# A change to a kernel

A Trainium2 kernel in Tile. Each change is traced through the code before it is run; then its result is given, and at the end why.

## The inputs

From the reference program:

~~~python
D_MODEL = 2048
BATCH = 1
SEQ = 256
DEPTH = 2
DIFF_HEADS = 8
DIFF_HEAD_DIM = 64
DIFF_WIDTH = DIFF_HEADS * 2 * DIFF_HEAD_DIM
PARTIAL_ROPE_DIM = DIFF_HEAD_DIM // 4
MLA_HEADS = 8
MLA_Q_RANK = 512
MLA_KV_RANK = 256
MLA_NOPE_DIM = 128
MLA_ROPE_DIM = 64
MLA_V_DIM = 128
MLA_WIDTH = MLA_HEADS * MLA_V_DIM
IN_SIZES = (DIFF_WIDTH, DIFF_WIDTH, DIFF_WIDTH, MLA_Q_RANK, MLA_KV_RANK, MLA_ROPE_DIM, D_MODEL, D_MODEL)
IN_COLS = 3 * DIFF_WIDTH + MLA_Q_RANK + MLA_KV_RANK + MLA_ROPE_DIM + 2 * D_MODEL
D_FF = -((-8 * D_MODEL) // (3 * 256)) * 256
PLE_DIM = 256
ROPE_THETA = 500000.0
Q_BLOCK = 128
NORM_EPS = 1e-6
SUBLN_EPS = 1e-5
kernel_name = 'hybrid_diffattn_mla_gated_encoder'
_drawn_inputs = setup_inputs
def setup_inputs(seed: int = 0) -> dict:
    key = jax.random.key(seed)
    ks = iter(jax.random.split(key, 32))
    f32 = jnp.float32
    def w(shape, fan_in):
        return jax.random.normal(next(ks), shape, f32) * (fan_in ** -0.5)
    def gain(shape):
        return 1.0 + 0.02 * jax.random.normal(next(ks), shape, f32)
    x = jax.random.normal(next(ks), (BATCH, SEQ, D_MODEL), f32)
    p = jax.random.normal(next(ks), (DEPTH, BATCH, SEQ, PLE_DIM), f32)
    offsets = jax.random.randint(next(ks), (BATCH, 1), 0, SEQ, dtype=jnp.int32)
    positions = jnp.arange(SEQ, dtype=jnp.int32)[None, :] + offsets
    return {
        'x': x,
        'p': p,
        'positions': positions,
        'g_mix': gain((DEPTH, D_MODEL)),
        'w_in': w((DEPTH, D_MODEL, IN_COLS), D_MODEL),
        'lambda_q1': 0.1 * jax.random.normal(next(ks), (DEPTH, DIFF_HEAD_DIM), f32),
        'lambda_k1': 0.1 * jax.random.normal(next(ks), (DEPTH, DIFF_HEAD_DIM), f32),
        'lambda_q2': 0.1 * jax.random.normal(next(ks), (DEPTH, DIFF_HEAD_DIM), f32),
        'lambda_k2': 0.1 * jax.random.normal(next(ks), (DEPTH, DIFF_HEAD_DIM), f32),
        'g_subln': gain((DEPTH, 2 * DIFF_HEAD_DIM)),
        'g_q_latent': gain((DEPTH, MLA_Q_RANK)),
        'w_q_up': w((DEPTH, MLA_Q_RANK, MLA_HEADS * (MLA_NOPE_DIM + MLA_ROPE_DIM)), MLA_Q_RANK),
        'g_kv_latent': gain((DEPTH, MLA_KV_RANK)),
        'w_kv_up': w((DEPTH, MLA_KV_RANK, MLA_HEADS * (MLA_NOPE_DIM + MLA_V_DIM)), MLA_KV_RANK),
        'w_branch_diff': w((DEPTH, DIFF_WIDTH, D_MODEL), DIFF_WIDTH),
        'w_branch_mla': w((DEPTH, MLA_WIDTH, D_MODEL), MLA_WIDTH),
        'w_out': w((DEPTH, D_MODEL, D_MODEL), D_MODEL),
        'g_ffn': gain((DEPTH, D_MODEL)),
        'w_gate_up': w((DEPTH, D_MODEL, 2 * D_FF), D_MODEL),
        'w_down': w((DEPTH, D_FF, D_MODEL), D_FF),
        'w_ple_in': w((DEPTH, PLE_DIM, D_MODEL), PLE_DIM),
        'g_ple': gain((DEPTH, D_MODEL)),
        'w_ple_gate': w((DEPTH, D_MODEL, D_MODEL), D_MODEL),
        'g_final': gain((D_MODEL,)),
    }
def setup_inputs(seed=0):
    import zlib
    import numpy as np
    out = dict(_drawn_inputs(seed))
    spreads = {}
    factors = {'g_mix': 3.196,
     'g_subln': 5.048,
     'g_q_latent': 8.0,
     'g_kv_latent': 8.0,
     'g_ffn': 3.364,
     'g_ple': 153.422,
     'g_final': 23.891}
    for name, (base, spread) in spreads.items():
        noise = np.random.default_rng([zlib.crc32(name.encode()), seed]).standard_normal(out[name].shape)
        drawn = base * np.exp(spread * noise) if base else spread * noise
        out[name] = jnp.asarray(drawn.astype(out[name].dtype))
    for name, factor in factors.items():
        out[name] = (out[name] * factor).astype(out[name].dtype)
    return out
~~~

## The kernel

This version passes the check below.

~~~python
import itertools
import math
from contextlib import ExitStack
import numpy as np
import concourse.bass as bass
import concourse.tile as tile
from concourse import mybir
from concourse._compat import with_exitstack
from concourse.masks import make_identity
F32 = mybir.dt.float32
F32R = mybir.dt.float32r
I32 = mybir.dt.int32
AF = mybir.ActivationFunctionType
ALU = mybir.AluOpType
AX = mybir.AxisListType
P = 128
T = 256
DM = 2048
NC = DM // P
DEPTH = 2
DH = 8
MH = 8
QR = 512
KVR = 256
DFF = 5632
NF = DFF // P
PLE = 256
THETA = 500000.0
EPS = 1e-6
SUB_EPS = 1e-5
MLA_SCALE = (128 + 64) ** -0.5
FF_PARTS = ((0, 14), (14, 28), (28, 44))
PT = 8
W_BUFS = 4
WARM = 8
BOTH = 6
PAD = 96 - 64 - 8
STEP = 48
FIRST = 7
NO_SYNC = mybir.DependencyInfo(mybir.DependencyClass.NoSync, mybir.DependencyReason.DATA)
TWO_PI = 2.0 * math.pi
C1 = 6.28125
C2 = float(np.float32(math.floor((TWO_PI - C1) * 2.0**20) / 2.0**20))
C3 = float(np.float32(TWO_PI - C1 - C2))
ROUND = 12582912.0
PI_IN = float(np.nextafter(np.float32(math.pi), np.float32(0)))
@with_exitstack
def encoder(ctx, tc, x, p, positions, cols, lams, wq, wk, wv, wcq, wckv, wkr, wga, wgb,
            w_q_up, w_kn, w_v, w_bd, w_bm, w_out, w_gate, w_up, w_down, w_pin, w_pg, rope_c, out):
    nc = tc.nc
    V, A, PE = nc.vector, nc.scalar, nc.tensor
    PSUM = bass.MemoryType.PSUM
    pool = lambda name, bufs=1, **k: ctx.enter_context(tc.tile_pool(name=name, bufs=bufs, **k))
    const = pool("const")
    wts = pool("wts")
    tmp = pool("tmp")
    stat = pool("stat")
    ps_mm = pool("ps_mm", 4, space=PSUM)
    ps_s = pool("ps_s", 2, space=PSUM)
    ps_at = pool("ps_at", 2, space=PSUM)
    def scratch(tag, bufs, n=T):
        return tmp.tile([P, n], F32, tag=tag, name=tag, bufs=bufs)
    def bank(ps=ps_at, tag="at", name="at", shape=(P, 2 * T)):
        return ps.tile(list(shape), F32, tag=tag, name=name)
    def tt(o, a, b, op):
        return V.tensor_tensor(out=o, in0=a, in1=b, op=op)
    def stt(o, a, s, b, op0, op1):
        return V.scalar_tensor_tensor(out=o, in0=a, scalar=s, in1=b, op0=op0, op1=op1)
    def ts(o, a, s1, s2, op0, op1=ALU.bypass):
        return V.tensor_scalar(out=o, in0=a, scalar1=s1, scalar2=s2, op0=op0, op1=op1)
    ua = [const.tile([P, 2 * T], F32R, name=f"ua{j}") for j in range(NC)]
    ub = [const.tile([P, 2 * T], F32R, name=f"ub{j}") for j in range(NC)]
    def slot(name):
        return lambda j, dt=F32: const.tile([P, 2, T], dt, tag=f"{name}{j}", name=f"{name}{j}")
    fa, fb, fc = slot("fa"), slot("fb"), slot("fc")
    def operand(t):
        return t.rearrange("p c t -> p (c t)")
    xT = const.tile([P, NC, T], F32, name="xT")
    gcol = const.tile([P, cols.shape[1] + PAD], F32, name="gcol")[:, : cols.shape[1]]
    rc = const.tile([P, rope_c.shape[1]], F32, name="rc")
    nc.scalar.dma_start(gcol, cols)
    off = {}
    at = 0
    for name, n in COLS:
        off[name] = at
        at += n
    def g(name, i=0):
        return gcol[:, off[name] + i : off[name] + i + 1]
    ident = const.tile([P, P], F32, name="ident")
    make_identity(nc, ident)
    ones_r = const.tile([P, P], F32R, name="ones")
    ones = ones_r.bitcast(F32)
    V.memset(ones, 1.0)
    times = const.tile([P, 6], F32, name="times")
    for k in range(6):
        nc.gpsimd.memset(times[:, k : k + 1], 64.0 * 0.25 ** (k % 3) * (EPS if k > 2 else 1.0 / DM))
    halves = rc[:, 4 : 4 + P]
    aside = [fa(j) for j in range(5)]
    posi = aside[0][:, 0, :].bitcast(I32)
    posf = aside[0][:, 1, :]
    def tables():
        V.tensor_copy(posf, posi)
        got = []
        for i, name in enumerate("pm"):
            ang, k, r, a = (aside[j + i][:, m, :] for j in (1, 3) for m in range(2))
            ts(ang, posf, rc[:, 2 * i : 2 * i + 1], None, ALU.mult)
            ts(k, ang, 1.0 / TWO_PI, ROUND, ALU.mult, ALU.add)
            ts(k, k, ROUND, None, ALU.subtract)
            stt(r, k, -C1, ang, ALU.mult, ALU.add)
            stt(r, k, -C2, r, ALU.mult, ALU.add)
            stt(r, k, -C3, r, ALU.mult, ALU.add)
            ts(r, r, PI_IN, -PI_IN, ALU.min, ALU.max)
            stt(a, r, -1.0, r, ALU.mult, ALU.min)
            ts(a, a, math.pi / 2, None, ALU.add)
            cs = const.tile([P, T], F32, name="cos_" + name)
            sn = const.tile([P, T], F32, name="sin_" + name)
            A.activation(cs, a, AF.Sin)
            A.activation(sn, r, AF.Sin)
            ts(sn, sn, rc[:, 2 * i + 1 : 2 * i + 2], None, ALU.mult)
            got += [cs, sn]
        return got
    neg_lam = const.tile([P, DEPTH], F32, name="neg_lam")
    gsub = const.tile([P, DEPTH], F32, name="gsub")
    lam_s = const.tile([P, DEPTH, 2], F32, name="lam_s")
    lam_in = tmp.tile([P, 2, T], F32, tag="E", name="lam_in", bufs=2).rearrange("p l (f d) -> p l f d", f=4)
    def small_loads():
        for o, i in (
            (rc, rope_c),
            (posi, positions.to_broadcast([P, T])),
            (lam_in, lams.to_broadcast([P, DEPTH * 256]).rearrange("p (l f d) -> p l f d", l=DEPTH, f=4)),
        ):
            tc.keep_in_program_order(nc.sync.dma_start(o, i))
    def lambdas():
        prs = fb(2)
        for i in range(DEPTH):
            lam_init = 0.8 - 0.6 * math.exp(-0.3 * i)
            pr = prs[:, i, :128].rearrange("p (f d) -> p f d", f=2)
            tt(pr, lam_in[:, i, 0:2, :], lam_in[:, i, 2:4, :], ALU.mult)
            V.tensor_reduce(out=lam_s[:, i, :], in_=pr, axis=AX.X, op=ALU.add)
            A.activation(lam_s[:, i, :], lam_s[:, i, :], AF.Exp)
            tt(neg_lam[:, i : i + 1], lam_s[:, i, 1:2], lam_s[:, i, 0:1], ALU.subtract)
            ts(neg_lam[:, i : i + 1], neg_lam[:, i : i + 1], -lam_init, None, ALU.add)
            ts(gsub[:, i : i + 1], g("g_subln", i), 1.0 - lam_init, None, ALU.mult)
    def piece(src, n, high=0, low=0):
        w = wts.tile([P, PT * P], F32, tag="w32", name="w32", bufs=W_BUFS)
        lo = wts.tile([P, PT * P + 64], F32R, tag="wlo", name="wlo", bufs=3)[:, low : low + PT * P]
        if not step:
            step.append(wts.tile([P, STEP], F32, tag="step", name="step", bufs=1))
            nc.gpsimd.memset(step[0], 0.0)
        hi = wts.tile([P, PT * P + 64], F32R, tag="whi", name="whi", bufs=3)[:, high : high + PT * P]
        m = n * P
        dst = w[:, :m]
        if len(src.shape) == 3:
            dst = dst.rearrange("p (a b) -> p a b", a=src.shape[1])
        nc.sync.dma_start(dst, src)
        last_split[:] = A.activation(hi[:, :m], w[:, :m], AF.Copy), tt(lo[:, :m], w[:, :m], hi[:, :m].bitcast(F32), ALU.subtract)
        if chores:
            with after_splits():
                chores.pop(0)()
        return hi, lo
    def squared(c):
        for j in range(c // 2, c // 2 + 2):
            sq0.append(fb(j))
            A.activation(sq0[j], xT[:, 2 * j : 2 * j + 2, :], AF.Square)
            if j:
                tt(sq0[0], sq0[0], sq0[j], ALU.add)
    last_split, last_mm, chores, sq0, step = [], [], [], [], []
    def after_splits():
        stack = ExitStack()
        for i in last_split:
            stack.enter_context(tc.issue_after(i.ins))
        return stack
    def emit(acc, hi, lo, at, us, first, last, inside=None):
        for j, u in enumerate(us):
            s, start, stop = slice((at + j) * P, (at + j + 1) * P), first and j == 0, last and j == len(us) - 1
            lead = PE.matmul(acc, hi[:, s], u, start=start, stop=False)
            if inside and inside[0] == j:
                with tc.issue_after(lead.ins):
                    inside[1]()
            rest = PE.matmul(acc[:, T:], lo[:, s], u[:, :T], start=False, stop=stop)
            if inside and inside[0] == j:
                tc.keep_in_program_order(rest)
    def product(src, us, inside=None):
        acc = bank(ps_mm, "mm", "mm")
        n = len(us)
        for a in range(0, n, PT):
            m = min(PT, n - a)
            hi, lo = piece(src[:, a * P : (a + m) * P], m)
            emit(acc, hi, lo, 0, us[a : a + m], a == 0, a + m == n, inside and (inside[0] - a, inside[1]))
        return acc
    def pair(src, us):
        n = len(us)
        hi, lo = piece(src.rearrange("n p m -> p n m"), 2 * n)
        for j in range(2):
            acc = bank(ps_mm, "mm", "mm")
            emit(acc, hi, lo, j * n, us, True, True)
            yield acc
    def joined(acc, o=None):
        t = scratch("join", 3)
        A.activation(t, acc[:, T:], AF.Copy)
        o = scratch("a", 4) if o is None else o
        tt(o, acc[:, :T], t, ALU.add)
        return o
    def split(u, src, gain=None):
        hi, lo = u[:, :T], u[:, T:]
        if gain is None:
            return A.activation(hi, src, AF.Copy), tt(lo, src, hi.bitcast(F32), ALU.subtract)
        return A.activation(hi, src, AF.Copy, scale=gain), stt(lo, src, gain, hi.bitcast(F32), ALU.mult, ALU.subtract)
    def rsqrt(src, n, eps, width):
        v, y, a = (stat.tile([P, 2 * DH], F32, tag="r" + s, name="r" + s, bufs=2)[:, :width] for s in "vya")
        ts(v, src, 1.0 / n, eps, ALU.mult, ALU.add)
        ts(y.bitcast(I32), v.bitcast(I32), -0.5, 1597463007.0, ALU.mult, ALU.add)
        for _ in range(3):
            stt(a, y, -0.5, y, ALU.mult, ALU.mult)
            tt(a, a, v, ALU.mult)
            stt(y, a, 1.5, y, ALU.add, ALU.mult)
        return y
    def rsqrt_column(src, y, tag):
        c = stat.tile([P, 3], F32, tag="c" + tag, name="c" + tag, bufs=1)
        h = stat.tile([P, 1], F32, tag="h" + tag, name="h" + tag, bufs=1)
        yield stt(c, times[:, :3], src, times[:, 3:], ALU.mult, ALU.add)
        yield ts(y.bitcast(I32), c[:, 0:1].bitcast(I32), -0.5, 1597463007.0 - 2.0**31, ALU.mult, ALU.add)
        for k in range(3):
            yield stt(h, y, c[:, k : k + 1], y, ALU.mult, ALU.mult)
            yield stt(y, h, -3.0, y, ALU.add, ALU.mult)
    def square_into(acc, src, first):
        if first:
            A.activation(acc, src, AF.Square)
        else:
            sq = scratch("sq", 2)
            A.activation(sq, src, AF.Square)
            tt(acc, acc, sq, ALU.add)
    def in_parts(sums):
        u = stat.tile([P, 2 * T], F32R, tag="sums", name="sums", bufs=1)
        split(u, sums)
        return u
    def row_norm(u):
        s = bank()
        for j in range(2):
            PE.matmul(s[:, :T], ones_r, u[:, j * T : (j + 1) * T], start=j == 0, stop=j == 1)
        v, a = (scratch("sh", 2) for _ in range(2))
        y = stat.tile([P, T], F32, tag="row", name="row", bufs=2)
        ts(v, s[:, :T], 1.0 / DM, EPS, ALU.mult, ALU.add)
        ts(y.bitcast(I32), v.bitcast(I32), -0.5, 1597463007.0, ALU.mult, ALU.add)
        for _ in range(3):
            stt(a, y, -0.5, y, ALU.mult, ALU.mult)
            tt(a, a, v, ALU.mult)
            stt(y, a, 1.5, y, ALU.add, ALU.mult)
        return y
    def column(row):
        t = scratch("sh", 2)
        c = stat.tile([P, 2], F32, tag="rcol", name="rcol", bufs=1)
        for b in range(2):
            tt(t[:, b * P : (b + 1) * P], row[:, b * P : (b + 1) * P], ident, ALU.mult)
        V.tensor_reduce(out=c, in_=t.rearrange("p (b t) -> p b t", b=2), axis=AX.X, op=ALU.add)
        return c
    def norm(sums, n):
        s = bank()
        for j, a in enumerate(sums):
            for b in range(2):
                PE.matmul(s[:, b : b + 1], a[:, b * P : (b + 1) * P], ones[:, 0:1], start=j + b == 0, stop=j + b == len(sums))
        return rsqrt(s[:, 0:2], n, EPS, 2)
    def spread(col, copied=True):
        s = bank()
        for b in range(2):
            PE.matmul(s[:, b * P : (b + 1) * P], col[:, b : b + 1].to_broadcast([P, P]), ident, start=b == 0, stop=b == 1)
        if not copied:
            return s[:, :T]
        row = stat.tile([P, T], F32, tag="row", name="row", bufs=2)
        A.activation(row, s[:, :T], AF.Copy)
        return row
    def normed(sums, *products):
        rows, parts = [], in_parts(sums)
        inside = (13, lambda: rows.append(row_norm(parts))), None, None
        got = [joined(product(w, us, inside=i)) for (w, us), i in zip(products, inside)]
        return rows[0], got
    def squares():
        return stat.tile([P, T], F32, tag="ssq", name="ssq", bufs=2)
    def stream(us, gain):
        acc = squares()
        def add(c):
            split(us[c], xT[:, c, :], g(gain, c))
            square_into(acc, xT[:, c, :], c == 0)
        return acc, add
    def accumulate(n, acc):
        tt(xT[:, n, :], xT[:, n, :], acc[:, :T], ALU.add)
        tt(xT[:, n, :], xT[:, n, :], acc[:, T:], ALU.add)
    krs = [const.tile([P, 2 * T], F32R, name=f"kr{j}") for j in range(2)]
    for t in krs:
        nc.gpsimd.memset(t.bitcast(F32), 0.0)
    def rotated(a, c_, s_, o=None):
        if o is None:
            r = bank()[:, :T]
            PE.matmul(r, halves, a, start=True, stop=True)
        else:
            r = a
        t = scratch("sh", 2)
        V.stream_shuffle(t, r, SWAP16)
        tt(t, t, s_, ALU.mult)
        tt(a, r, c_, ALU.mult)
        tt(a, a, t, ALU.add)
        if o is None:
            for j, t in enumerate(krs):
                split(t[64 * j : 64 * j + 64], a[64 * j : 64 * j + 64])
        else:
            split(o, a)
    def narrow(src, us):
        acc = bank(ps_mm, "mm", "mm")
        w = wts.tile([P, PT * P], F32, tag="w32", name="w32", bufs=W_BUFS)
        nc.sync.dma_start(w, src)
        w = w.rearrange("p (c m) -> p c m", m=64)
        for a in range(0, NC, PT):
            both = wts.tile([P, PT * P + 64], F32R, tag="whi", name="whi", bufs=3)[:, : PT * P]
            hi, lo = (both.rearrange("p (c f m) -> p c f m", f=2, m=64)[:, :, f, :] for f in range(2))
            part = w[:, a : a + PT, :]
            A.activation(hi, part, AF.Copy)
            tt(lo, part, hi.bitcast(F32), ALU.subtract)
            for j in range(PT):
                PE.matmul(acc, both[:, j * P : (j + 1) * P], us[a + j], start=a + j == 0, stop=a + j == NC - 1)
        return acc
    def three(q, k):
        return [(q[:, :T], k[:, T:]), (q[:, T:], k[:, :T]), (q[:, :T], k[:, :T])]
    def scores(*maps):
        Ss = [bank(ps_s, "S", "S", (P, 2, T)) for _ in maps]
        for b in range(2):
            for j in range(len(maps[0])):
                for S, pairs in reversed(list(zip(Ss, maps))):
                    q, k = pairs[j]
                    PE.matmul(S[:, b, :], q[:, b * P : (b + 1) * P], k, start=j == 0, stop=j == len(pairs) - 1)
        return Ss
    def exps(S, E, scale):
        nm, sm, rs = (stat.tile([P, 2], F32, tag=t, name=t, bufs=4) for t in ("nm", "sm", "rsum"))
        V.tensor_reduce(out=nm, in_=S, axis=AX.X, op=ALU.max, negate=True)
        ts(nm, nm, scale, None, ALU.mult)
        for b in range(2):
            last_exp[0] = A.activation(E[:, b, :], S[:, b, :], AF.Exp, bias=nm[:, b : b + 1], scale=scale, accum_out=sm[:, b : b + 1])
        V.reciprocal(out=rs, in_=sm)
        return rs
    def turned(W, parts=False):
        tp = bank(shape=(P, 2, T))
        for kb in range(2):
            for b in range(2):
                PE.transpose(tp[:, kb, b * P : (b + 1) * P], W[:, b, kb * P : (kb + 1) * P], ident)
        wt = [tmp.tile([P, 2, T], F32R if parts else F32, tag="wt", name="wt", bufs=4) for _ in range(1 + parts)]
        A.activation(wt[0], tp, AF.Copy)
        if not parts:
            return wt[0]
        tt(wt[1], tp, wt[0].bitcast(F32), ALU.subtract)
        return wt
    def head(vals, kb, h):
        return vals[:, kb, h // 4, (h % 4) * P : (h % 4 + 1) * P]
    def weights(tag="E", dt=F32):
        return tmp.tile([P, 2, T], dt, tag=tag, name=tag, bufs=2)
    last_exp = [None]
    SWAP16 = [(j + 16) % 32 for j in range(32)]
    ROPE16 = [(j + 8) if j < 8 else (j - 8) if j < 16 else j for j in range(32)]
    def values(src, us, load=None):
        vals = stat.tile([P, 2, 2, 512], F32, tag="vals", name="vals", bufs=1)
        n = len(us)
        order = [(half, a, 2) for half in range(2) for a in range(0, n, 2)]
        if load:
            order = [(half, a, 1) for a in range(BOTH) for half in range(2)] + [(0, a, 1) for a in range(BOTH, n)] + [(1, a, 2) for a in range(BOTH, n, 2)]
        banks = {}
        for half, a, m in order:
            if a == 0:
                banks[half] = [bank(ps_mm, "mm", "mmv") for _ in range(2)]
            if load and not half and (a < BOTH or a % 2 == 0):
                load(a, 1 if a < BOTH else 2)
            hi, lo = piece(src[half][:, a * 512 : (a + m) * 512], 4 * m, 32, 16)
            for j in range(m):
                s = slice(j * 512, (j + 1) * 512)
                for b in range(2):
                    xh = us[a + j][:, b * P : (b + 1) * P]
                    xl = us[a + j][:, T + b * P : T + (b + 1) * P]
                    PE.matmul(banks[half][b], xh, hi[:, s], start=a + j == 0, stop=False)
                    PE.matmul(banks[half][b], xl, hi[:, s], start=False, stop=False)
                    last_mm[:] = [PE.matmul(banks[half][b], xh, lo[:, s], start=False, stop=a + j == n - 1)]
            if half or a + m < n:
                yield
            if a + m == n:
                for b in range(2):
                    A.activation(vals[:, b, half, :], banks[half][b], AF.Copy)
                if not half:
                    yield vals
    A.activation(lam_s[:, 0, :], ones[:, 0:2], AF.Copy)
    warm = bank()
    for _ in range(WARM):
        PE.matmul(warm[:, :P], ones, ones, start=True, stop=True)
    def load(c, m):
        tc.keep_in_program_order(nc.sync.dma_start(xT[:, c : c + m, :], x[:, c : c + m, :]))
        for j in range(c, c + m):
            split(ua[j], xT[:, j, :], g("g_mix0", j))
    for L in range(DEPTH):
        steps = values(wv[L], ua, None if L else load)
        for vd in steps:
            if L == 0 and vd is not None:
                chores.extend(lambda c=c: squared(c) for c in range(0, NC, 4))
                next(steps)
                small_loads()
                for _ in range(3):
                    next(steps)
                with after_splits():
                    tt(sq0[0][:, 0, :], sq0[0][:, 0, :], sq0[0][:, 1, :], ALU.add)
                    parts_ = in_parts(sq0[0][:, 0, :])
                    R = row_norm(parts_)
                    next(steps)
                    rcol = column(R)
                    cos_p, sin_p, cos_m, sin_m = tables()
                    lambdas()
                break
            if L:
                parts_ = in_parts(acc)
                next(steps)
                R = row_norm(parts_)
                next(steps)
                rcol = column(R)
                break
        for v in steps:
            vd = vd if v is None else v
        for b in range(2):
            ts(vd[:, b], vd[:, b], rcol[:, b : b + 1], None, ALU.mult)
        cr, sr, crm, srm = (t[:, j, :] for t in (fc(0), fc(1)) for j in range(2))
        for o, t in ((cr, cos_p), (sr, sin_p), (crm, cos_m), (srm, sin_m)):
            tt(o, t, R, ALU.mult)
        qk = [(ub[h], operand(fa(h, F32R))) for h in range(DH)]
        def queries_keys(h, *inside):
            for which, w in enumerate((wq, wk)):
                a = joined(product(w[L, h], ua, inside=(8, inside[which]) if inside else None))
                sh = scratch("sh", 2)
                V.stream_shuffle(sh, a, ROPE16)
                tt(sh, sh, sr, ALU.mult)
                tt(a, a, cr, ALU.mult)
                tt(a, a, sh, ALU.add)
                split(qk[h][which], a)
        cq, ckv = ub[8:12], ub[12:14]
        qn, kn, qr = [], [], ub[14:]
        def latent(us, w, raws):
            ss = squares()
            for c in range(len(us)):
                tt(raws[c], joined(product(w[L, c], ua)), R, ALU.mult)
                square_into(ss, raws[c], c == 0)
            return ss
        def latent_norm(us, gain, raws, col):
            rl = spread(col)
            for c in range(len(us)):
                stt(raws[c], raws[c], g(f"{gain}{L}", c), rl, ALU.mult, ALU.mult)
                split(us[c], raws[c])
        def keys_up(n):
            for acc in pair(w_kn[L, n : n + 2], ckv):
                kn.append(operand(fb(len(kn), F32R)))
                split(kn[-1], joined(acc))
        def queries_up(n):
            for acc in pair(w_q_up[L, n : n + 2], cq):
                if n < MH:
                    qn.append(operand(fa(len(qn), F32R)))
                    split(qn[-1], joined(acc))
                else:
                    if n > MH:
                        qr.append(operand(fc(len(qr) - 2, F32R)))
                    at = qr[len(qr) - 1] if n > MH else qr[ropes[0]]
                    rotated(joined(acc), cos_m, sin_m, at)
                    ropes[0] += 1
        ropes = [0]
        raws = [t[:, m, :] for t in (fb(5), fb(6), fb(7)) for m in range(2)]
        rq, rkv = raws[:4], raws[4:]
        skv = latent(ckv, wckv, rkv)
        sq = latent(cq, wcq, rq)
        lcols = []
        queries_keys(0, lambda: lcols.append(norm([skv], KVR)), lambda: lcols.append(norm([sq], QR)))
        queries_keys(1, lambda: latent_norm(ckv, "g_kv_latent", rkv, lcols[0]), lambda: latent_norm(cq, "g_q_latent", rq, lcols[1]))
        def beside():
            for h in range(2, DH):
                if h < 6:
                    keys_up(2 * h - 4)
                elif h == 7:
                    rotated(joined(narrow(wkr[L], ua)), crm, srm)
                yield
                queries_keys(h)
                yield
            settle(0)
            for n in (8, 0, 2, 10):
                gate(wga, gate_a, next(todo))
                queries_up(n)
                yield
            settle(4)
            for n in (4, 6):
                gate(wga, gate_a, next(todo))
                queries_up(n)
            gate(wga, gate_a, next(todo))
        def gate(w, store, n):
            tt(store(n), joined(product(w[L, n], ua)), R, ALU.mult)
        def gate_a(n):
            if n < FIRST:
                return gate_tile(n)
            if n % 2 == 0 or n == FIRST:
                gas.append(fa(n // 2))
            return gas[-1][:, n % 2, :]
        def gate_tile(n):
            if n == len(early):
                early.append(scratch("sq", 2) if n < 2 else scratch("sig", 2) if n < 4 else stat.tile([P, T], F32, tag=f"early{n}", name=f"early{n}", bufs=1))
            return early[n]
        def gate_b(n):
            if n % 2 == 0:
                gbs.append(fb(n // 2))
            return gbs[n // 2][:, n % 2, :]
        gas, gbs, early = [], [], []
        todo = iter(range(2 * NC))
        def fill_gate():
            n = next(todo)
            gate(*((wga, gate_a, n) if n < NC else (wgb, gate_b, n - NC)))
        def sigmoid(sg):
            si = A.activation(sg, sg, AF.Sigmoid)
            tc.add_manual_dep(si.ins, last_exp[0].ins.name, NO_SYNC, reason="one change of tables")
        fill = beside()
        od, ods = [], ub[:8]
        ssd = stat.tile([P, 2 * DH], F32, tag="ssd", name="ssd", bufs=1)
        def diff_weights(h):
            q, k = qk[h]
            E = [weights(), weights("E1")]
            halves = [slice(c * 64, (c + 1) * 64) for c in range(2)]
            r = [exps(S, e, 0.125) for S, e in zip(scores(*(three(q[d], k[d]) for d in halves)), E)]
            ts(r[1], r[1], neg_lam[:, L : L + 1], None, ALU.mult)
            for b in range(2):
                A.activation(E[0][:, b, :], E[0][:, b, :], AF.Copy, scale=r[0][:, b : b + 1])
                stt(E[0][:, b, :], E[1][:, b, :], r[1][:, b : b + 1], E[0][:, b, :], ALU.mult, ALU.add)
            return E[0]
        def diff_out(h, W):
            wt = turned(W)
            yield
            o = bank()
            for b in range(2):
                for kb in range(2):
                    PE.matmul(o[:, b * P : (b + 1) * P], wt[:, kb, b * P : (b + 1) * P], head(vd, kb, h), start=kb == 0, stop=kb == 1)
            f = fa(h)
            od.append(f[:, 0, :])
            A.activation(od[h], o[:, :T], AF.Copy)
            for b in range(2):
                A.activation(f[:, 1, :P], od[h][:, b * P : (b + 1) * P], AF.Square, accum_out=ssd[:, 2 * h + b : 2 * h + b + 1])
        def settle(h0):
            rd = rsqrt(ssd[:, 2 * h0 : 2 * h0 + 8], P, SUB_EPS, 8)
            for h in range(h0, h0 + 4):
                t = bank()
                for b in range(2):
                    o, j = od[h][:, b * P : (b + 1) * P], 2 * (h - h0) + b
                    ts(o, o, rd[:, j : j + 1], None, ALU.mult)
                    PE.transpose(t[:, b * P : (b + 1) * P], o, ident)
                split(ods[h], t[:, :T], gsub[:, L : L + 1])
        def pipelined(weigh, put, heads, step):
            W = weigh(0)
            for h in range(heads):
                step()
                nxt = weigh(h + 1) if h + 1 < heads else None
                out = put(h, W)
                next(out)
                step()
                next(out, None)
                W = nxt
        pipelined(diff_weights, diff_out, DH, lambda: next(fill, None))
        for _ in fill:
            pass
        vm, = (v for v in values(w_v[L], ckv) if v is not None)
        oms = ub[8:]
        def mla_weights(h):
            E = weights()
            S, = scores(three(qn[h], kn[h]) + three(qr[h // 2], krs[h % 2]))
            r = exps(S, E, MLA_SCALE)
            for b in range(2):
                ts(E[:, b, :], E[:, b, :], r[:, b : b + 1], None, ALU.mult)
            return E
        def mla_out(h, W):
            v = head(vm, slice(None), h)
            vs = weights("E1", F32R)
            vh, vl = vs[:, :, :P], vs[:, :, P:]
            A.activation(vh, v, AF.Copy)
            tt(vl, v, vh.bitcast(F32), ALU.subtract)
            wh, wl = turned(W, True)
            yield
            o = bank()
            for kb in range(2):
                for j, (a, b) in enumerate(((vh, wh), (vh, wl), (vl, wh))):
                    PE.matmul(o[:, :T], a[:, kb, :], b[:, kb, :], start=kb + j == 0, stop=kb + j == 3)
            split(oms[h], o[:, :T])
        pipelined(mla_weights, mla_out, MH, fill_gate)
        for n in todo:
            gate(wgb, gate_b, n - NC)
        ms, merged = ua, []
        for n in range(NC):
            ga = early[n] if n < FIRST else gas[n // 2 - FIRST // 2][:, n % 2, :]
            gb = gbs[n // 2][:, n % 2, :]
            with ExitStack() as stack:
                if n > 1:
                    stack.enter_context(tc.issue_after(merged[n - 2].ins))
                sigmoid(ga)
                sigmoid(gb)
            yd = joined(product(w_bd[L, n], ods))
            tt(yd, yd, ga, ALU.mult)
            ym = joined(product(w_bm[L, n], oms))
            tt(ym, ym, gb, ALU.mult)
            tt(yd, yd, ym, ALU.add)
            merged.append(split(ms[n], yd)[0])
        acc, add = stream(ub, f"g_ffn{L}")
        for n in range(NC):
            accumulate(n, product(w_out[L, n], ms))
            add(n)
        R, pre = normed(acc, (w_gate[L, 0], ub), (w_up[L, 0], ub), (w_gate[L, 1], ub))
        pT, es = ua[14:], []
        raw = fb(0)
        nc.scalar.dma_start(raw, p[L])
        for c in range(2):
            split(pT[c], raw[:, c, :])
        for part, (f0, f1) in enumerate(FF_PARTS):
            for f in range(f0, f1):
                a = pre.pop(0) if pre else joined(product(w_gate[L, f], ub))
                tt(a, a, R, ALU.mult)
                s = scratch("sig", 2)
                A.activation(s, a, AF.Sigmoid)
                tt(a, a, s, ALU.mult)
                tt(a, a, R, ALU.mult)
                b = pre.pop(0) if pre else joined(product(w_up[L, f], ub))
                tt(b, b, a, ALU.mult)
                split(ua[f - f0], b)
            last = part == len(FF_PARTS) - 1
            if last:
                acc, add = stream(ub, f"g_ple{L}")
            for n in range(NC):
                accumulate(n, product(w_down[L, n][:, f0 * P : f1 * P], ua[: f1 - f0]))
                if part == 1 and n % 2 == 0:
                    es.append(fa(n // 2))
                    for j, acc_ in enumerate(pair(w_pin[L, n : n + 2], pT)):
                        joined(acc_, es[-1][:, j, :])
                if last:
                    add(n)
        R, pre = normed(acc, *((w_pg[L, n], ub) for n in range(3)))
        final = L == DEPTH - 1
        if final:
            acc = squares()
            def add(n):
                square_into(acc, xT[:, n, :], n == 0)
                A.activation(xT[:, n, :], xT[:, n, :], AF.Copy, scale=g("g_final", n))
        else:
            acc, add = stream(ua, f"g_mix{L + 1}")
        for n in range(NC - 2 * final):
            a = pre.pop(0) if pre else joined(product(w_pg[L, n], ub))
            tt(a, a, R, ALU.mult)
            s = scratch("sig", 2)
            A.activation(s, a, AF.Sigmoid)
            tt(s, s, es[n // 2][:, n % 2, :], ALU.mult)
            tt(xT[:, n, :], xT[:, n, :], s, ALU.add)
            add(n)
    def halves_of(t):
        return t.rearrange("p (h t) -> p h t", h=2)
    ends = (NC - 2, NC - 1)
    whole = {NC - 2: PT, NC - 1: 1}
    parts, banks, tiles_ = {}, {}, {}
    def matmul(*args, **kw):
        return tc.keep_in_program_order(PE.matmul(*args, **kw))
    for n in ends:
        parts[n] = [piece(w_pg[L, n][:, a * P : (a + PT) * P], PT) for a in (0, PT)]
        m = banks[n, 0] = bank(ps_mm, "mm", "mm")
        for j, u in enumerate(ub):
            w, (hi, lo) = slice(j % PT * P, (j % PT + 1) * P), parts[n][j // PT]
            if j < whole[n]:
                matmul(m, hi[:, w], u, start=j == 0, stop=False)
            else:
                matmul(halves_of(m)[:, :, :P], hi[:, w], halves_of(u)[:, :, :P], start=False, stop=False)
            matmul(m[:, T:], lo[:, w], u[:, :T], start=False, stop=j == NC - 1)
    for n in ends:
        m = banks[n, 1] = bank(ps_mm, "mm", "mm")
        for j in range(whole[n], NC):
            w = slice(j % PT * P, (j % PT + 1) * P)
            matmul(halves_of(m[:, :T]), parts[n][j // PT][0][:, w], halves_of(ub[j])[:, :, P:], start=j == whole[n], stop=j == NC - 1)
        tiles_[n] = [scratch(tag, bufs) for tag, bufs in (("join", 3), ("a", 4), ("sig", 2))]
    gains = []
    sqs = [scratch("sq", 2) for _ in range(2)]
    cols_ = [stat.tile([P, 1], F32, tag=f"fin{b}", name=f"fin{b}", bufs=1) for b in range(2)]
    def features(n, b):
        t = slice(b * P, (b + 1) * P)
        m, (rest, *buffers) = banks[n, 0], tiles_[n]
        a, s = (x[:, t] for x in buffers)
        first = n == NC - 2
        if b == 0:
            A.activation(rest if first else rest[:, :P], m[:, T:] if first else m[:, T : 3 * P], AF.Copy)
            if first:
                yield tt(rest, m[:, :T], rest, ALU.add)
                yield tt(a, rest[:, :P], R[:, t], ALU.mult)
            else:
                yield tt(a, m[:, :P], rest[:, :P], ALU.add)
                yield tt(a, a, R[:, t], ALU.mult)
        else:
            if not first:
                yield tt(rest[:, P:], m[:, P:T], rest[:, P:], ALU.add)
            m = banks[n, 1]
            yield tt(a, m[:, P:T], rest[:, P:], ALU.add)
            yield tt(a, m[:, :P], a, ALU.add)
            yield tt(a, a, R[:, t], ALU.mult)
        sigmoid_ = A.activation(s, a, AF.Sigmoid)
        if b == 0 and not first:
            with tc.issue_after(sigmoid_.ins):
                A.activation(rest[:, P:], m[:, 3 * P :], AF.Copy)
        yield tt(s, s, es[n // 2][:, n % 2, t], ALU.mult)
        x_ = xT[:, n, t]
        i = tt(x_, x_, s, ALU.add)
        A.activation(sqs[b][:, n % 2 * P : (n % 2 + 1) * P], x_, AF.Square)
        gains.append(A.activation(x_, x_, AF.Copy, scale=g("g_final", n)))
        yield i
    def transposed(b, q, into, c0=0, c1=4):
        for c in range(c0, c1):
            tc.keep_in_program_order(PE.transpose(into[:, c * P : (c + 1) * P], xT[:, 4 * q + c, b * P : (b + 1) * P], ident))
        return into
    def factors(b):
        s = bank()
        for j, a in enumerate((acc[:, b * P : (b + 1) * P], sqs[b][:, :P], sqs[b][:, P:])):
            matmul(s[:, 0:1], a, ones[:, 0:1], start=j == 0, stop=j == 2)
        return rsqrt_column(s[:, 0:1], cols_[b], f"fin{b}")
    def scaled(o, src, col, engine):
        if engine is A:
            A.activation(o, src, AF.Copy, scale=col)
        else:
            ts(o, src, col, None, ALU.mult)
    def store(b, q, srcs, col, engines):
        o = wts.tile([P, PT * P], F32, tag="w32", name="w32", bufs=W_BUFS)[:, : len(srcs) * 2 * T]
        for k, (src, engine) in enumerate(zip(srcs, engines)):
            scaled(o[:, k * 2 * T : (k + 1) * 2 * T], src, col, engine)
        tc.keep_in_program_order(nc.sync.dma_start(out[b, :, q * 2 * T : (q + len(srcs)) * 2 * T], o))
    def S_bank():
        return operand(bank(ps_s, "S", "S", (P, 2, T)))
    def mm_bank():
        return bank(ps_mm, "mm", "mm")
    def steps(which, n):
        for _ in range(n):
            tc.keep_in_program_order(next(which))
    for _ in features(NC - 2, 0):
        pass
    first, second, third = features(NC - 1, 0), features(NC - 2, 1), features(NC - 1, 1)
    for which, n in ((first, 2), (second, 1), (first, 2), (second, 2), (third, 3)):
        steps(which, n)
    column = factors(0)
    for which, n in ((column, 2), (third, 1), (column, 2), (second, 1), (column, 1), (second, 1), (column, 1), (third, 1), (column, 1), (third, 1), (column, 1)):
        steps(which, n)
    t0 = [transposed(0, q, get()) for q, get in enumerate((S_bank, S_bank, mm_bank, mm_bank))]
    t1 = [transposed(1, q, mm_bank()) for q in range(2)]
    steps(factors(1), 8)
    t1.append(transposed(1, 2, bank()))
    store(0, 0, t0[:1], cols_[0], (A,))
    with tc.issue_after(gains[-1].ins):
        for q, m in ((1, 1), (2, 2)):
            store(0, q, t0[q : q + m], cols_[0], (A, A))
    t1.append(transposed(1, 3, S_bank()))
    for q in (0, 2):
        store(1, q, t1[q : q + 2], cols_[1], (V, A))
COLS = [("g_mix0", 16), ("g_mix1", 16), ("g_ffn0", 16), ("g_ffn1", 16), ("g_ple0", 16), ("g_ple1", 16), ("g_final", 16),
        ("g_q_latent0", 4), ("g_q_latent1", 4), ("g_kv_latent0", 2), ("g_kv_latent1", 2), ("g_subln", 2)]
LATENT_ORDER = [q // 32 * 16 + q % 16 + q % 32 // 16 * 32 for q in range(64)]
def rope_constants():
    c = np.zeros((P, 4 + P), np.float32)
    f32 = np.float32
    for base, dim in ((0, 16), (2, 64)):
        inv = f32(THETA) ** (-np.arange(0, dim, 2, dtype=f32) / f32(dim))
        for q in range(P):
            d = q % 64 if dim < 64 else LATENT_ORDER[q % 64]
            if d < dim:
                c[q, base] = inv[d % (dim // 2)]
                c[q, base + 1] = -1.0 if d < dim // 2 else 1.0
    for q in range(P):
        for m in (q, q ^ 64):
            c[q, 4 + m] = 1.0
    return c
def tiles(w):
    d, k, n = w.shape
    w = w.reshape(d, k // P, P, n // P, P).transpose(0, 3, 2, 1, 4)
    return np.ascontiguousarray(w).reshape(d, n // P, P, k)
def wide(w):
    d, k, n = w.shape
    w = w.reshape(d, k // P, P, n // 512, 512).transpose(0, 3, 2, 1, 4)
    return np.ascontiguousarray(w).reshape(d, n // 512, P, k // P * 512)
def columns(v):
    return v.reshape(-1, P).T
def laid_out(a):
    a = {k: np.asarray(v) for k, v in a.items()}
    w_in = a["w_in"]
    cut = np.cumsum([0, 1024, 1024, 1024, QR, KVR, 64, DM, DM])
    z = [w_in[:, :, cut[j] : cut[j + 1]] for j in range(8)]
    up = a["w_q_up"].reshape(DEPTH, QR, MH, 192)
    kv = a["w_kv_up"].reshape(DEPTH, KVR, MH, 256)
    flat = lambda w: w.reshape(w.shape[0], w.shape[1], -1)
    named = {f"{n}{i}": a[n][i] for n in ("g_mix", "g_ffn", "g_ple", "g_q_latent", "g_kv_latent") for i in range(DEPTH)}
    named["g_final"] = a["g_final"]
    named["g_subln"] = a["g_subln"]
    return {
        "x": np.ascontiguousarray(a["x"][0].T.reshape(NC, P, T).transpose(1, 0, 2)),
        "p": np.ascontiguousarray(a["p"][:, 0].transpose(0, 2, 1).reshape(DEPTH, 2, P, T).transpose(0, 2, 1, 3)),
        "positions": np.ascontiguousarray(a["positions"]),
        "cols": np.ascontiguousarray(np.concatenate([columns(named[n]) for n, _ in COLS], axis=1)),
        "lams": np.ascontiguousarray(np.stack([a["lambda_q1"], a["lambda_q2"], a["lambda_k1"], a["lambda_k2"]], axis=1).reshape(1, -1)),
        "wq": tiles(z[0]), "wk": tiles(z[1]), "wv": wide(z[2]), "wcq": tiles(z[3]), "wckv": tiles(z[4]),
        "wkr": np.ascontiguousarray(z[5][:, :, LATENT_ORDER].reshape(DEPTH, NC, P, 64).transpose(0, 2, 1, 3)).reshape(DEPTH, P, NC * 64), "wga": tiles(z[6]), "wgb": tiles(z[7]),
        "w_q_up": tiles(np.concatenate([flat(up[..., :128]), flat(up[..., 128:][..., LATENT_ORDER])], axis=2)),
        "w_kn": tiles(flat(kv[..., :128])), "w_v": wide(flat(kv[..., 128:])),
        "w_bd": tiles(a["w_branch_diff"]), "w_bm": tiles(a["w_branch_mla"]), "w_out": tiles(a["w_out"]),
        "w_gate": tiles(a["w_gate_up"][:, :, :DFF]), "w_up": tiles(a["w_gate_up"][:, :, DFF:]),
        "w_down": tiles(a["w_down"]), "w_pin": tiles(a["w_ple_in"]), "w_pg": tiles(a["w_ple_gate"]),
        "rope_c": rope_constants(),
    }
def kernel(**inputs):
    import concourse.bacc as bacc
    from concourse.bass_utils import run_bass_kernel_spmd
    nc = bacc.Bacc("TRN2", target_bir_lowering=False, num_devices=1, dynamic_dma_scratch_size=8192)
    arrays, args = {}, []
    for name, a in laid_out(inputs).items():
        arrays[f"in_{name}"] = a
        args.append(nc.dram_tensor(f"in_{name}", a.shape, mybir.dt.from_np(a.dtype), kind="ExternalInput").ap())
    args.append(nc.dram_tensor("out_y", (2, P, DM), F32, kind="ExternalOutput").ap())
    with tile.TileContext(nc, schedule_with_timeline_sim=True) as tc:
        encoder(tc, *args)
    r = run_bass_kernel_spmd(nc, [arrays], core_ids=[0])
    y = r.results[0]["out_y"]
    return np.ascontiguousarray(y).reshape(1, T, DM)
~~~

## The check

Each version is built for the chip and then run in the instruction-level simulator with its race detector on. The run must end, and the outputs must be finite and agree with the reference within bounds. A version can fail by a data race, a semaphore race, a deadlock, NaN or inf, wrong values, a read of memory that it has not written, or a refusal by the build. The simulator fills memory that was never written with NaN and refuses most reads of bytes that still belong to an earlier tile. Tile gives a tile its slot at its first write; tiles of one tag take their slots in the order in which the code first writes them, while other ready work may be reordered; a deadlock over slots is found when the kernel is built. The race detector takes semaphore waits and drains, with what follows from them, as order. Queue order serves between TensorE's matmuls and transposes, except in the row-tile case below; on another engine it does not order a compute instruction's write after an earlier compute instruction's read, whatever the distance. It also counts as data races, when nothing orders them, two engines on one PSUM bank and 32-partition quadrant, reads included; two matmuls from different row tiles of one tiling mode into one bank and quadrant; and two Pool instructions in which different Q7 cores both read or both write the same 16 partitions, the cores being counted from each operand's start partition. A wait on an engine's compute instruction covers its earlier compute instructions. Most reads of SBUF or PSUM bytes last written under another tensor's name are refused, padding included.

## Change 1, to the kernel above

~~~diff
--- before.py
+++ after.py
@@ -331,9 +331,13 @@
     def exps(S, E, scale):
         nm, sm, rs = (stat.tile([P, 2], F32, tag=t, name=t, bufs=4) for t in ("nm", "sm", "rsum"))
         V.tensor_reduce(out=nm, in_=S, axis=AX.X, op=ALU.max, negate=True)
-        ts(nm, nm, scale, None, ALU.mult)
+        if isinstance(scale, float):
+            ts(nm, nm, scale, None, ALU.mult)
+        else:
+            tt(nm, nm, scale, ALU.mult)
         for b in range(2):
-            last_exp[0] = A.activation(E[:, b, :], S[:, b, :], AF.Exp, bias=nm[:, b : b + 1], scale=scale, accum_out=sm[:, b : b + 1])
+            factor = scale if isinstance(scale, float) else scale[:, b : b + 1]
+            last_exp[0] = A.activation(E[:, b, :], S[:, b, :], AF.Exp, bias=nm[:, b : b + 1], scale=factor, accum_out=sm[:, b : b + 1])
         V.reciprocal(out=rs, in_=sm)
         return rs
     def turned(W, parts=False):
@@ -425,7 +429,7 @@
         qk = [(ub[h], operand(fa(h, F32R))) for h in range(DH)]
         def queries_keys(h, *inside):
             for which, w in enumerate((wq, wk)):
-                a = joined(product(w[L, h], ua, inside=(8, inside[which]) if inside else None))
+                a = joined(product(w[L, h], ua, inside=(8, inside[which]) if inside and inside[which] else None))
                 sh = scratch("sh", 2)
                 V.stream_shuffle(sh, a, ROPE16)
                 tt(sh, sh, sr, ALU.mult)
@@ -434,11 +438,15 @@
                 split(qk[h][which], a)
         cq, ckv = ub[8:12], ub[12:14]
         qn, kn, qr = [], [], ub[14:]
-        def latent(us, w, raws):
+        def latent(us, w, raws=None, gain=None):
             ss = squares()
             for c in range(len(us)):
-                tt(raws[c], joined(product(w[L, c], ua)), R, ALU.mult)
-                square_into(ss, raws[c], c == 0)
+                a = joined(product(w[L, c], ua))
+                raw = raws[c] if raws else a
+                tt(raw, a, R, ALU.mult)
+                square_into(ss, raw, c == 0)
+                if gain:
+                    split(us[c], raw, g(f"{gain}{L}", c))
             return ss
         def latent_norm(us, gain, raws, col):
             rl = spread(col)
@@ -460,14 +468,16 @@
                     at = qr[len(qr) - 1] if n > MH else qr[ropes[0]]
                     rotated(joined(acc), cos_m, sin_m, at)
                     ropes[0] += 1
-        ropes = [0]
-        raws = [t[:, m, :] for t in (fb(5), fb(6), fb(7)) for m in range(2)]
-        rq, rkv = raws[:4], raws[4:]
+        def queries_scale(col):
+            qscale.append(stat.tile([P, 2], F32, tag="qscale", name="qscale", bufs=1))
+            ts(qscale[0], col, MLA_SCALE, None, ALU.mult)
+        ropes, qscale = [0], []
+        rkv = [fb(7)[:, m, :] for m in range(2)]
         skv = latent(ckv, wckv, rkv)
-        sq = latent(cq, wcq, rq)
+        sq = latent(cq, wcq, gain="g_q_latent")
         lcols = []
-        queries_keys(0, lambda: lcols.append(norm([skv], KVR)), lambda: lcols.append(norm([sq], QR)))
-        queries_keys(1, lambda: latent_norm(ckv, "g_kv_latent", rkv, lcols[0]), lambda: latent_norm(cq, "g_q_latent", rq, lcols[1]))
+        queries_keys(0, lambda: lcols.append(norm([skv], KVR)), lambda: queries_scale(norm([sq], QR)))
+        queries_keys(1, lambda: latent_norm(ckv, "g_kv_latent", rkv, lcols[0]), None)
         def beside():
             for h in range(2, DH):
                 if h < 6:
@@ -563,7 +573,7 @@
         def mla_weights(h):
             E = weights()
             S, = scores(three(qn[h], kn[h]) + three(qr[h // 2], krs[h % 2]))
-            r = exps(S, E, MLA_SCALE)
+            r = exps(S, E, qscale[0])
             for b in range(2):
                 ts(E[:, b, :], E[:, b, :], r[:, b : b + 1], None, ALU.mult)
             return E
~~~

### Trace

1. Hunks in diff order.
 - `exps`: `scale` may be a float or a [P, 2] tile. It adds a `tt` on `nm` and a pointer `scale=factor` on the Exp activation.
 - `queries_keys`: accepts a None entry in `inside`.
 - `latent`: `raws` becomes optional and a `gain` name is added. With no `raws` the work stays in the "a" scratch tile, and `split` into `us[c]` happens at once.
 - Before `beside`: a new `queries_scale` with a `qscale` tile (stat pool, bufs=1, [P, 2]). `rkv` moves to `[fb(7)[:, m, :] for m in range(2)]`; fb(5) and fb(6) are no longer used for raw latents. The query `latent_norm` call goes.
 - `mla_weights`: passes `qscale[0]` to `exps`.

2. Arithmetic of the moved norm. Formerly `latent_norm` multiplied each query latent by its gain and by the row `rl`. Now `split(us[c], raw, g(f"{gain}{L}", c))` applies the gain only. Is the dropped factor restored everywhere? `cq` is read only by `queries_up`, which feeds `qn` and, through `rotated(..., cos_m, sin_m, at)`, `qr`. Both are linear per token, so the factor leaves the score as one number per query. `norm` puts tokens on partitions: `PE.matmul(s[:, b : b + 1], a[:, b * P : (b + 1) * P], ones[:, 0:1], ...)`. `scores` puts query block b on the partitions of `S[:, b, :]`. Column b of `qscale` therefore matches. The sum of squares is taken from `raw` before the gain, as before. Values are consistent.

3. `exps` with a tile. `nm` is minus the row maximum, and `tt(nm, nm, scale, ALU.mult)` is [P, 2] by [P, 2], all F32 in SBUF. The scale is positive, so the exponent stays at most about 0. The activation takes bias and scale as [P, 1] operands; the Trainium skill's ScalarE page allows per-partition pointer operands for both. In the differential heads `scale` is 0.125, a float, and takes the old path. Legal.

4. `qscale` lifetime. Is it written before it is read? `queries_keys(0, ..., lambda: queries_scale(norm([sq], QR)))` reaches `inside` for `wk`. In `product`, `inside[0] - a` is 8 at a=0 (no j matches) and 0 at a=8, so the lambda runs once. `mla_weights` comes much later. One tile per layer, bufs=1, and layer 1's first write follows layer 0's last Exp. The closure finds `qscale` because it is assigned in `encoder` before any call.

5. `inside` with None: `queries_keys(1, lambda..., None)` gives which=1 the value None, and the added `and inside[which]` yields None. That closes.

6. Query latents in the scratch tile: `raw = raws[c] if raws else a`. The "a" tile has 4 slots. Its accesses after `joined` are `tt` in place, the square and the two instructions of `split`, all emitted before the next trip, so it frees promptly. The destinations `ub[8:12]` are read later by `queries_up`, and `oms` overwrites them after that, in program order. In layer 1 their previous readers are the `w_pg` products, which Tile tracks. No fault.

7. Now `rkv = [fb(7)[:, m, :] for m in range(2)]`. How many tiles does it make? `slot` returns `lambda j, dt=F32: const.tile([P, 2, T], dt, tag=f"{name}{j}", ...)`, so every call makes a new tile. The element expression of a list comprehension is evaluated on each trip. m=0 calls `fb(7)` and gives tile A, sliced `[:, 0, :]`; m=1 calls `fb(7)` again and gives tile B, sliced `[:, 1, :]`. The removed line named its tiles in `for t in (fb(5), fb(6), fb(7))`, which called each of them once and took both halves of one tile. The `const` pool is `pool("const")`, bufs=1, so A and B share the single slot of tag fb7.

8. Does A release its slot before B's first write? `skv = latent(ckv, wckv, rkv)` by hand in layer 0:
 - c=0: `tt(raw, a, R, ALU.mult)` writes A (first write, takes the fb7 slot once the `sq0[7]` tile is done); `square_into(ss, raw, True)` reads A.
 - c=1: `tt(raw, a, R, ALU.mult)` with raw = B is B's first write, so it needs the fb7 slot. A has to be released first.
 - A's release waits for all accesses of A. Beyond the square, these are in `latent_norm(ckv, "g_kv_latent", rkv, lcols[0])`: `stt(raws[c], raws[c], g(...), rl, ...)` and `split(us[c], raws[c])` for c=0.

9. Could those accesses of A run without B? `rl = spread(col)`, with col = `lcols[0]` = `norm([skv], KVR)`. The matmuls of `norm` read `skv`, which `square_into(ss, raw, False)` completes at c=1 by `tt(acc, acc, sq, ALU.add)` after squaring B. The chain is: B's first write waits for A's release; the release waits for `stt` on A; that waits for `rl`; that waits for `norm`; that waits for the square of B; that waits for B's write. This is a closed cycle.

10. Might reordering break it? Every link is a data dependence or the one-slot limit, so no choice of ready work helps. Nor can B be placed before A: A is first written first, and even the reverse order would leave B held by its own `latent_norm` accesses while A's square is needed for `skv`. It happens in layer 0 already, and the scheduler has to allocate the slot, so the build finds it.

11. Remaining place: the removed `spread` for queries frees use of tag "row", and `norm`'s "ry" column for queries is consumed at once by `ts(qscale[0], col, ...)`. kn's later `fb(5)` and `fb(6)` writes have fewer predecessors. No added fault.

12. Weighing: the arithmetic, operand legality and `qscale` ordering hold up. The two `fb(7)` calls, however, place two simultaneously needed tiles in one slot, with a cycle through the key/value norm that holds on every schedule. The forecast is a slot deadlock found while the kernel is built, before any value is computed.

Verdict before the run: it deadlocks (chance of passing: 3 in 100).

### Result

The version deadlocked.

~~~text
DeadlockException: Deadlock detected!
Tile fb7_668 (needed by I-770, InstTensorTensor from kernel.py::66) is waiting for a slot of tag 'fb7' (without tag= or offset=, a tile's tag is its name) of pool 'const' (bufs=1); all of that tag's slots are held by fb7_667.
Tile whi_1211 (needed by I-1213, InstActivation from kernel.py::156) is waiting for a slot of tag 'whi' (without tag= or offset=, a tile's tag is its name) of pool 'wts' (bufs=3); all of that tag's slots are held by whi_1018, whi_1091, whi_1166.
Tile w32_1399 (needed by I-1402, InstDMACopy from kernel.py::155) is waiting for a slot of tag 'w32' (without tag= or offset=, a tile's tag is its name) of pool 'wts' (bufs=4); all of that tag's slots are held by w32_1209, w32_1231, w32_1302, w32_1377.
If the tiles on a line above must be live at the same time, raise bufs= for their tag or give some of them another tag.
  line 823, in kernel: with tile.TileContext(nc, schedule_with_timeline_sim=True) as tc:
~~~

## Trying a fix

Steps 7 to 9 found this fault: `fb7_667` is tile A, holding the single slot (bufs=1) that `fb7_668`, tile B, needs for I-770. The `whi` and `w32` waits are later weight pieces, likely stalled behind it. One `fb(7)` call must supply both halves.

~~~diff
--- before.py
+++ after.py
@@ -473,5 +473,5 @@
             ts(qscale[0], col, MLA_SCALE, None, ALU.mult)
         ropes, qscale = [0], []
-        rkv = [fb(7)[:, m, :] for m in range(2)]
+        rkv = [t[:, m, :] for t in (fb(7),) for m in range(2)]
         skv = latent(ckv, wckv, rkv)
         sq = latent(cq, wcq, gain="g_q_latent")
~~~

Both key/value latents now lie in the two halves of one tile, so the second multiply needs no new slot and the cycle through `norm` is gone. `kn[7]` takes tag fb7 only after `latent_norm` has finished with it. The remaining risk is what the deadlock hid: the pointer scale of the Exp. It looks sound, so passing is likely. Chance of passing: 92 in 100.

The patched version passed the check.

The run confirms the one-line repair: the build finishes, and the tile scale in `exps` and the early query split pass with it, though the patched version was not run on a chip. For the check it cures the fault, adds no order beyond what the data need, and gives up no part of the change. Two tags, as in `[fb(j)[:, 0, :] for j in (6, 7)]`, would likely do too (not run).

## Why change 1 failed

The rule comes from the code and the message: each call of `slot`'s lambda makes a new tile, and tiles of one tag share that tag's slots in its pool, here one. A tile whose last reader depends on the next tile's first write can then never hand its slot over. Before the change, `for t in (fb(5), fb(6), fb(7))` called each once, ahead of the slicing.

On a chip. The build stops while the instructions are being ordered, so no program exists and nothing reaches a chip.

The trace in hindsight. Steps 7 to 9 decided it, and they hold: two calls of `fb(7)`, one slot, and a cycle through `norm`. Recounted: `inside` 8 gives 8 at a=0 and 0 at a=8, so the lambda runs once; `cq` is read only by `queries_up`; `sq0[7]` is indeed the earlier `fb7` tile in layer 0. The first run bears out step 10: no reordering freed the slot. The scale arithmetic of steps 2 to 4 never ran in the failing version; the patched version keeps it and passed.

To carry over. When a tile-making call moves into the element expression of a comprehension or into a loop body, check whether it now runs once per trip, and whether its tag has slots for all the tiles that must be live at the same time.
